# Mixer rework: half-partition query/key score products, second softmax map kept in PSUM, folded RMS-norm scaling, and a new bank plan for values and attention

A Trainium2 kernel in Tile, reviewed for correctness before it was run.

## The reference

~~~python
import math
import jax, jax.numpy as jnp
from jax import lax
import numpy as np
D_MODEL = 1024
BATCH = 1
SEQ = 512
DEPTH = 2
MIX_WIDTH = D_MODEL
CONV_CH = MIX_WIDTH // 2
CONV_GROUPS = 8
CONV_K = 31
DIFF_WIDTH = MIX_WIDTH - CONV_CH
HEAD_DIM = 64
N_DIFF_HEADS = DIFF_WIDTH // (2 * HEAD_DIM)
D_FF = 2816
NUM_BUCKETS = 32
MAX_DISTANCE = 128
BLOCK_Q = 128
EPS = 1e-6
IN_COLS = 2 * CONV_CH + 3 * DIFF_WIDTH
kernel_name = "hybrid_conformer_conv_diffattn_macaron"
def rms_norm(x, g):
    xf = x.astype(jnp.float32)
    y = xf * lax.rsqrt(jnp.mean(xf * xf, axis=-1, keepdims=True) + EPS)
    return (y * g.astype(jnp.float32)).astype(x.dtype)
def swiglu(h, w_gate, w_up, w_down):
    return (jax.nn.silu(h @ w_gate) * (h @ w_up)) @ w_down
def lambda_init_fn(layer_idx):
    return 0.8 - 0.6 * math.exp(-0.3 * layer_idx)
def rel_bucket(n):
    max_exact = NUM_BUCKETS // 2
    nf = jnp.maximum(n, 1).astype(jnp.float32)
    large = max_exact + (jnp.log(nf / max_exact) / math.log(MAX_DISTANCE / max_exact)
                         * (NUM_BUCKETS - max_exact)).astype(jnp.int32)
    large = jnp.minimum(large, NUM_BUCKETS - 1)
    return jnp.where(n < max_exact, n, large)
def conv_module(a, g, conv_w, conv_b, conv_norm):
    u = a * jax.nn.sigmoid(g)
    rhs = conv_w[:, None, :].astype(u.dtype)
    y = lax.conv_general_dilated(u, rhs, window_strides=(1,), padding=[(CONV_K - 1, 0)],
                                 dimension_numbers=("NWC", "WIO", "NWC"),
                                 feature_group_count=CONV_CH)
    y = y + conv_b
    return jax.nn.silu(rms_norm(y, conv_norm))
def diff_attention(q, k, v, rel_bias, lam, lam_init, subln_g):
    B, H, _, S, d = q.shape
    nb = S // BLOCK_Q
    scale = 1.0 / math.sqrt(d)
    qb = q.reshape(B, H, 2, nb, BLOCK_Q, d).transpose(3, 0, 1, 2, 4, 5)
    k_pos = jnp.arange(S, dtype=jnp.int32)
    bias_tab = rel_bias.astype(jnp.float32)
    def block(args):
        qi, i = args
        q_pos = i * BLOCK_Q + jnp.arange(BLOCK_Q, dtype=jnp.int32)
        dist = q_pos[:, None] - k_pos[None, :]
        bias = bias_tab[rel_bucket(jnp.maximum(dist, 0))].transpose(2, 0, 1)
        s = jnp.einsum("bhmqd,bhmkd->bhmqk", qi, k).astype(jnp.float32) * scale
        s = s + bias[None, :, None]
        s = jnp.where((dist >= 0)[None, None, None], s, -1e30)
        p = jax.nn.softmax(s, axis=-1)
        a = p[:, :, 0] - lam * p[:, :, 1]
        return jnp.einsum("bhqk,bhkd->bhqd", a.astype(v.dtype), v)
    o = lax.map(block, (qb, jnp.arange(nb, dtype=jnp.int32)))
    o = o.transpose(1, 0, 3, 2, 4).reshape(B, S, H, 2 * d)
    o = rms_norm(o, subln_g) * (1.0 - lam_init)
    return o.reshape(B, S, H * 2 * d)
def setup_inputs(seed: int = 0) -> dict:
    key = jax.random.key(seed)
    ks = jax.random.split(key, 24)
    f32 = jnp.float32
    def nrm(k, shape, scale):
        return jax.random.normal(k, shape, f32) * scale
    def gain(k, shape):
        return 1.0 + 0.02 * jax.random.normal(k, shape, f32)
    L = DEPTH
    return {
        "x": jax.random.normal(ks[0], (BATCH, SEQ, D_MODEL), f32),
        "rel_bias": nrm(ks[1], (NUM_BUCKETS, N_DIFF_HEADS), 0.5),
        "ffn1_norm": gain(ks[2], (L, D_MODEL)),
        "ffn1_w_gate": nrm(ks[3], (L, D_MODEL, D_FF), D_MODEL ** -0.5),
        "ffn1_w_up": nrm(ks[4], (L, D_MODEL, D_FF), D_MODEL ** -0.5),
        "ffn1_w_down": nrm(ks[5], (L, D_FF, D_MODEL), D_FF ** -0.5),
        "mix_norm": gain(ks[6], (L, D_MODEL)),
        "w_in": nrm(ks[7], (L, D_MODEL, IN_COLS), D_MODEL ** -0.5),
        "conv_w": nrm(ks[8], (L, CONV_K, CONV_CH), CONV_K ** -0.5),
        "conv_b": nrm(ks[9], (L, CONV_CH), 0.02),
        "conv_norm": gain(ks[10], (L, CONV_CH)),
        "q_norm": gain(ks[11], (L, HEAD_DIM)),
        "k_norm": gain(ks[12], (L, HEAD_DIM)),
        "lambda_q1": nrm(ks[13], (L, HEAD_DIM), 0.1),
        "lambda_k1": nrm(ks[14], (L, HEAD_DIM), 0.1),
        "lambda_q2": nrm(ks[15], (L, HEAD_DIM), 0.1),
        "lambda_k2": nrm(ks[16], (L, HEAD_DIM), 0.1),
        "subln_norm": gain(ks[17], (L, 2 * HEAD_DIM)),
        "w_out": nrm(ks[18], (L, MIX_WIDTH, D_MODEL), MIX_WIDTH ** -0.5),
        "ffn2_norm": gain(ks[19], (L, D_MODEL)),
        "ffn2_w_gate": nrm(ks[20], (L, D_MODEL, D_FF), D_MODEL ** -0.5),
        "ffn2_w_up": nrm(ks[21], (L, D_MODEL, D_FF), D_MODEL ** -0.5),
        "ffn2_w_down": nrm(ks[22], (L, D_FF, D_MODEL), D_FF ** -0.5),
    }
def reference(x, rel_bias, ffn1_norm, ffn1_w_gate, ffn1_w_up, ffn1_w_down, mix_norm, w_in,
              conv_w, conv_b, conv_norm, q_norm, k_norm, lambda_q1, lambda_k1, lambda_q2,
              lambda_k2, subln_norm, w_out, ffn2_norm, ffn2_w_gate, ffn2_w_up, ffn2_w_down):
    B, S, _ = x.shape
    H, d = N_DIFF_HEADS, HEAD_DIM
    splits = np.cumsum([CONV_CH, CONV_CH, DIFF_WIDTH, DIFF_WIDTH]).tolist()
    for l in range(DEPTH):
        x = x + 0.5 * swiglu(rms_norm(x, ffn1_norm[l]), ffn1_w_gate[l], ffn1_w_up[l], ffn1_w_down[l])
        h = rms_norm(x, mix_norm[l])
        a, g, q, k, v = jnp.split(h @ w_in[l], splits, axis=-1)
        conv_out = conv_module(a, g, conv_w[l], conv_b[l], conv_norm[l])
        q = q.reshape(B, S, H, 2, d).transpose(0, 2, 3, 1, 4)
        k = k.reshape(B, S, H, 2, d).transpose(0, 2, 3, 1, 4)
        q = rms_norm(q, q_norm[l])
        k = rms_norm(k, k_norm[l])
        v = v.reshape(B, S, H, 2 * d).transpose(0, 2, 1, 3)
        lam_init = lambda_init_fn(l)
        lam = (jnp.exp(jnp.sum(lambda_q1[l].astype(jnp.float32) * lambda_k1[l].astype(jnp.float32)))
               - jnp.exp(jnp.sum(lambda_q2[l].astype(jnp.float32) * lambda_k2[l].astype(jnp.float32)))
               + lam_init)
        diff_out = diff_attention(q, k, v, rel_bias, lam, lam_init, subln_norm[l])
        x = x + jnp.concatenate([conv_out, diff_out], axis=-1) @ w_out[l]
        x = x + 0.5 * swiglu(rms_norm(x, ffn2_norm[l]), ffn2_w_gate[l], ffn2_w_up[l], ffn2_w_down[l])
    return x
_drawn_inputs = setup_inputs
def setup_inputs(seed=0):
    import zlib
    import numpy as np
    out = dict(_drawn_inputs(seed))
    spreads = {}
    factors = {'ffn1_norm': 4.381,
     'conv_norm': 16.654,
     'q_norm': 5.292,
     'k_norm': 6.567,
     'lambda_q1': 2.735,
     'subln_norm': 15.885,
     'ffn2_norm': 6.408}
    for name, (base, spread) in spreads.items():
        noise = np.random.default_rng([zlib.crc32(name.encode()), seed]).standard_normal(out[name].shape)
        drawn = base * np.exp(spread * noise) if base else spread * noise
        out[name] = __import__('jax').numpy.asarray(drawn.astype(out[name].dtype))
    for name, factor in factors.items():
        out[name] = (out[name] * factor).astype(out[name].dtype)
    return out
~~~

## The kernel before

This version passed the check below.

~~~python
import math
from contextlib import ExitStack
import numpy as np
import concourse.bass as bass
import concourse.tile as tile
from concourse import mybir
from concourse._compat import with_exitstack
from concourse.masks import make_identity
F32 = mybir.dt.float32
F32R = mybir.dt.float32r
I32 = mybir.dt.int32
AF = mybir.ActivationFunctionType
ALU = mybir.AluOpType
AX = mybir.AxisListType
P = 128
DEPTH = 2
SEQ = 512
DM = 1024
KT = DM // P
NT = SEQ // P
DFF = 2816
FT = DFF // P
HALF = FT // 2
CC = 512
CT = CC // P
TAPS = 31
PAD = TAPS - 1
HEADS = 4
HD = 64
VD = 2 * HD
NBUCKET = 32
MAXDIST = 128
EPS = 1e-6
MASK = -1e30
RLEN = 640
STATS_AT = 5
SPACE = 344
POOL_TAPS = (TAPS, 0, 0, 10)
_COLS = [
    ("ffn1_norm", KT), ("mix_norm", KT), ("ffn2_norm", KT), ("conv_w", CT * TAPS),
    ("conv_b", CT), ("conv_norm", CT), ("q_norm", 1), ("k_norm", 1), ("subln_norm", 1),
]
_AT, NPAR = {}, 0
for _n, _w in _COLS:
    _AT[_n] = NPAR
    NPAR += _w
def lambda_init(layer):
    return 0.8 - 0.6 * math.exp(-0.3 * layer)
@with_exitstack
def trunk(ctx: ExitStack, tc: tile.TileContext, xt, par, lamv, relb, onehot,
          gu1, dn1, wag, wqkv, wout, gu2, dn2, out):
    nc = tc.nc
    V, S, G, T = nc.vector, nc.scalar, nc.gpsimd, nc.tensor
    const = ctx.enter_context(tc.tile_pool(name="const", bufs=1))
    small = ctx.enter_context(tc.tile_pool(name="small", bufs=2))
    act = ctx.enter_context(tc.tile_pool(name="act", bufs=1))
    wp = ctx.enter_context(tc.tile_pool(name="wp", bufs=1))
    tmp = ctx.enter_context(tc.tile_pool(name="tmp", bufs=2))
    psum = ctx.enter_context(tc.tile_pool(name="psum", bufs=1, space=bass.MemoryType.PSUM))
    dram = ctx.enter_context(tc.tile_pool(name="dram", bufs=1, space=bass.MemoryType.DRAM))
    def f32(ap):
        return ap.bitcast(F32)
    BANKS = {"mm": 2, "sc": 2, "po": 2, "tp": 1, "y": 1}
    def bank(tag, name):
        return psum.tile([P, 512], F32, tag=tag, name=name, bufs=BANKS[tag])
    def chunk(src, eng=None, cuts=1):
        raw = wp.tile([P, 1024], F32, tag="wraw", name="wraw", bufs=4)
        hi = wp.tile([P, 1024], F32R, tag="whi", name="whi", bufs=5)
        lo = wp.tile([P, 1024], F32R, tag="wlo", name="wlo", bufs=5)
        n = 1024 // cuts
        for c in range(cuts):
            s = slice(c * n, (c + 1) * n)
            nc.sync.dma_start(raw[:, s], src[:, s])
            S.activation(hi[:, s], raw[:, s], AF.Copy)
            (eng or V).tensor_tensor(out=lo[:, s], in0=raw[:, s], in1=f32(hi[:, s]), op=ALU.subtract)
        return hi, lo
    def mm3(ps, w, x, start, stop, pin=False):
        (wh, wl), (xh, xl) = w, x
        first = T.matmul(ps, wh, xh, start=start, stop=False)
        if pin:
            tc.keep_in_program_order(first)
        T.matmul(ps, wh, xl, start=False, stop=False)
        T.matmul(ps, wl, xh, start=False, stop=stop)
    x = act.tile([P, KT, SEQ], F32, tag="x", name="x")
    acth = act.tile([P, KT, SEQ], F32R, tag="acth", name="acth")
    actl = act.tile([P, KT, SEQ], F32R, tag="actl", name="actl")
    pars = []
    for l in range(DEPTH):
        pt = const.tile([P, NPAR], F32, tag=f"par{l}", name=f"par{l}")
        pars.append(pt)
    nc.scalar.dma_start(pars[0], par[0])
    nc.sync.dma_start(x[:, 0, :], xt[0])
    lead = [chunk(gu1[0, 0, i], cuts=2) for i in range(2)]
    for k in range(1, KT):
        nc.sync.dma_start(x[:, k, :], xt[k])
    nc.gpsimd.dma_start(pars[1], par[1])
    ident = const.tile([P, P], F32, tag="ident", name="ident")
    make_identity(nc, ident)
    ones = const.tile([P, P], F32, tag="ones", name="ones")
    G.memset(ones, 1.0)
    ones_r = const.tile([P, P + SPACE], F32R, tag="ones_r", name="ones_r")[:, :P]
    V.tensor_scalar(ones_r, ones, 1.0, None, op0=ALU.mult)
    mhalf = const.tile([P, 16], F32, tag="mhalf", name="mhalf")
    G.memset(mhalf, -0.5)
    def col(l, name, i=0):
        c = _AT[name] + i
        return pars[l][:, c : c + 1]
    def rsqrt(v, n, use=""):
        y = small.tile([P, n], F32, tag=f"rs_y{n}{use}", name="rs_y")
        G.tensor_tensor(y, v, mhalf[:, :n], op=ALU.pow)
        return y
    def rows_rstd(s, dim, use="", pin=False):
        ps = bank("y", "ps_rows")
        for j in range(NT):
            mm = T.transpose(ps[:, j * P : (j + 1) * P], s[:, j * P : (j + 1) * P], ident)
            if pin:
                tc.keep_in_program_order(mm)
        v = small.tile([P, NT], F32, tag=f"rowv{use}", name="rowv")
        V.tensor_reduce(v, ps.rearrange("p (j c) -> p j c", j=NT), axis=AX.X, op=ALU.add)
        V.tensor_scalar(v, v, 1.0 / dim, EPS, op0=ALU.mult, op1=ALU.add)
        return rsqrt(v, NT, use)
    def spread(rc, tag, pin=False, split=False):
        parts, dt, left = [rc], F32, ones
        if split:
            hi = small.tile([P, NT], F32R, tag="rc_hi", name="rc_hi")
            V.tensor_scalar(hi, rc, 1.0, None, op0=ALU.mult)
            lo = small.tile([P, NT], F32, tag="rc_lo", name="rc_lo")
            V.tensor_tensor(lo, rc, f32(hi), op=ALU.subtract)
            parts, dt, left = [f32(hi), lo], F32R, ones_r
        ps = bank("y", "ps_spread")
        for n, part in enumerate(parts):
            dg = tmp.tile([P, NT, P], dt, tag=("diag", "sq")[n], name="diag", bufs=1 + n)
            V.tensor_tensor(
                dg, ident.unsqueeze(1).broadcast_to([P, NT, P]),
                part.unsqueeze(2).broadcast_to([P, NT, P]), op=ALU.mult,
            )
            mm = T.matmul(ps, left, dg.rearrange("p j c -> p (j c)"), start=n == 0, stop=n == len(parts) - 1)
            if pin:
                tc.keep_in_program_order(mm)
        r = act.tile([P, SEQ], F32, tag=tag, name=tag)
        S.activation(r, ps, AF.Copy)
        return r
    class Prep:
        def __init__(self, l, gain):
            self.l, self.gain = l, gain
            self.hi, self.lo = acth, actl
            self.s = tmp.tile([P, SEQ], F32, tag="ssum", name="ssum", bufs=1)
        def tile(self, k):
            g = col(self.l, self.gain, k)
            S.activation(self.hi[:, k, :], x[:, k, :], AF.Copy, scale=g)
            V.scalar_tensor_tensor(
                self.lo[:, k, :], x[:, k, :], g, f32(self.hi[:, k, :]), op0=ALU.mult, op1=ALU.subtract
            )
            if k == 0:
                S.activation(self.s, x[:, k, :], AF.Square)
            else:
                sq = tmp.tile([P, SEQ], F32, tag="sq", name="sq")
                S.activation(sq, x[:, k, :], AF.Square)
                G.tensor_tensor(self.s, self.s, sq, op=ALU.add)
        def __getitem__(self, k):
            return self.hi[:, k, :], self.lo[:, k, :]
    def wpart(w, b, n=P):
        return w[0][:, b * n : (b + 1) * n], w[1][:, b * n : (b + 1) * n]
    def products(pr, w, ps, i, pin=False):
        for k in range(KT):
            mm3(ps, wpart(w[i], k), pr[k], k == 0, k == KT - 1, pin=pin and k == 0)
    def first_products(pr, w, ps, early=False):
        if not early:
            rc = rows_rstd(pr.s, DM)
            r = spread(rc, "rb", split=True)
        for k in range(KT):
            if early and k == STATS_AT:
                rc = rows_rstd(pr.s, DM, pin=True)
            for i in range(2):
                mm3(ps[0][i], wpart(w[0][i], k), pr[k], k == 0, k == KT - 1, pin=early and k in (0, STATS_AT))
        for i in range(2):
            for k in range(KT):
                if early and i == 0 and k == STATS_AT:
                    r = spread(rc, "rb", pin=True)
                mm3(ps[1][i], wpart(w[1][i], k), pr[k], k == 0, k == KT - 1, pin=early and k in (0, STATS_AT))
        return rc, r
    def pair_banks(turn):
        tag = ("sc", "po", "mm")[turn % 3]
        return [bank(tag, "ps_pair") for _ in range(2)]
    def ffn(pr, gu, dn, after, lead=None, aside=None):
        with tc.tile_pool(name="ffn", bufs=1) as fp:
            r = None
            for half in range(2):
                hh = fp.tile([P, HALF, SEQ], F32R, tag="hh", name="hh")
                hl = fp.tile([P, HALF, SEQ], F32R, tag="hl", name="hl")
                held = []
                for mm in range(HALF):
                    m = half * HALF + mm
                    if m == 4 and aside:
                        aside(fp)
                    w = lead if lead and m == 0 else [chunk(gu[m, 0]), chunk(gu[m, 1])]
                    held.append((mm, w, pair_banks(m)))
                    if m == 0:
                        continue
                    if m == 1:
                        _, r = first_products(pr, [h[1] for h in held], [h[2] for h in held])
                    else:
                        for i in range(2):
                            products(pr, w, held[-1][2][i], i)
                    for n, _, ps in held:
                        gs = fp.tile([P, SEQ], F32, tag="gs", name="gs", bufs=2)
                        V.tensor_tensor(gs, ps[0], r, op=ALU.mult)
                        sg = fp.tile([P, SEQ], F32, tag="sg", name="sg", bufs=2)
                        S.activation(sg, gs, AF.Silu)
                        us = fp.tile([P, SEQ], F32, tag="us", name="us", bufs=2)
                        V.tensor_tensor(us, ps[1], r, op=ALU.mult)
                        V.tensor_tensor(us, us, sg, op=ALU.mult)
                        S.activation(hh[:, n, :], us, AF.Copy)
                        V.tensor_tensor(hl[:, n, :], us, f32(hh[:, n, :]), op=ALU.subtract)
                    held = []
                w = None
                for m in range(KT):
                    ps = bank("mm", "ps_d")
                    for kk in range(HALF):
                        b = m * HALF + kk
                        if b % 8 == 0:
                            w = chunk(dn[half, b // 8])
                        mm3(ps, wpart(w, b % 8), (hh[:, kk, :], hl[:, kk, :]), kk == 0, kk == HALF - 1)
                    V.scalar_tensor_tensor(x[:, m, :], ps, 0.5, x[:, m, :], op0=ALU.mult, op1=ALU.add)
                    if half == 1:
                        after(m)
    bias = const.tile([P, HEADS, SEQ], F32, tag="bias", name="bias")
    def make_bias(bp):
        ext = small.tile([NBUCKET + 1, HEADS], F32, tag="relb", name="relb", bufs=1)
        V.memset(ext, MASK)
        nc.gpsimd.dma_start(ext[:NBUCKET, :], relb)
        oh = bp.tile([NBUCKET + 1, RLEN], F32, tag="oneh", name="oneh", bufs=1)
        nc.gpsimd.dma_start(oh, onehot)
        row = bp.tile([HEADS, RLEN], F32, tag="brow", name="brow", bufs=1)
        for a, n in ((0, 512), (512, RLEN - 512)):
            ps = bank("tp", "ps_bias")
            T.matmul(ps[:HEADS, :n], ext, oh[:, a : a + n], start=True, stop=True)
            V.tensor_scalar(row[:, a : a + n], ps[:HEADS, :n], -1.0, None, op0=ALU.mult)
        d1 = dram.tile([HEADS, RLEN], F32, tag="d1", name="d1")
        d2 = dram.tile([HEADS, P, RLEN], F32, tag="d2", name="d2")
        nc.gpsimd.dma_start(d1, row)
        nc.gpsimd.dma_start(d2, d1.unsqueeze(1).broadcast_to([HEADS, P, RLEN]))
        skew = bass.AP(d2.tensor, d2.offset + P - 1, [[RLEN - 1, P], [P * RLEN, HEADS], [1, SEQ]])
        nc.gpsimd.dma_start(bias, skew)
    nlam, gq, gsub, ghalf = [], [], [], []
    def make_scalars(bp):
        for l in range(DEPTH):
            lv = bp.tile([P, 4, HD], F32, tag="lamv", name="lamv", bufs=1)
            nc.gpsimd.dma_start(lv, lamv[l].partition_broadcast(P))
            pr = bp.tile([P, 2, HD], F32, tag="lamp", name="lamp", bufs=1)
            V.tensor_tensor(pr[:, 0, :], lv[:, 0, :], lv[:, 1, :], op=ALU.mult)
            V.tensor_tensor(pr[:, 1, :], lv[:, 2, :], lv[:, 3, :], op=ALU.mult)
            d = small.tile([P, 2], F32, tag="lamd", name="lamd", bufs=1)
            V.tensor_reduce(d, pr, axis=AX.X, op=ALU.add)
            e = small.tile([P, 2], F32, tag="lame", name="lame", bufs=1)
            S.activation(e, d, AF.Exp)
            nl = const.tile([P, 1], F32, tag=f"nlam{l}", name=f"nlam{l}")
            V.scalar_tensor_tensor(nl, e[:, 1:2], -lambda_init(l), e[:, 0:1], op0=ALU.add, op1=ALU.subtract)
            nlam.append(nl)
            g = const.tile([P, 2], F32, tag=f"gq{l}", name=f"gq{l}")
            V.memset(g, 0.0)
            for m in range(2):
                d = slice(m * HD, (m + 1) * HD)
                V.scalar_tensor_tensor(
                    g[d, m : m + 1], col(l, "q_norm")[d], -1.0 / math.sqrt(HD), col(l, "k_norm")[d],
                    op0=ALU.mult, op1=ALU.mult,
                )
            gq.append(g)
            g = const.tile([P, 1], F32, tag=f"gsub{l}", name=f"gsub{l}")
            V.tensor_scalar(g, col(l, "subln_norm"), 1.0 - lambda_init(l), None, op0=ALU.mult)
            gsub.append(g)
            g = const.tile([P, CT], F32, tag=f"ghalf{l}", name=f"ghalf{l}")
            c = _AT["conv_norm"]
            V.tensor_scalar(g, pars[l][:, c : c + CT], 0.5, None, op0=ALU.mult)
            ghalf.append(g)
            c = _AT["conv_w"]
            V.tensor_scalar(pars[l][:, c : c + CT * TAPS], pars[l][:, c : c + CT * TAPS], 0.5, None, op0=ALU.mult)
    def mixer(l, pr, after):
        with tc.tile_pool(name="mix", bufs=1) as mp, tc.tile_pool(name="mt", bufs=2) as mt:
            us = [None] * CT
            row = {}
            turn = iter(range(12))
            held = []
            def conv_in(c):
                w = [chunk(wag[l, c, i], V if c < 3 else G) for i in range(2)]
                held.append((c, w, pair_banks(next(turn))))
                if c == 0:
                    return
                if c == 1:
                    rc, row["b"] = first_products(pr, [h[1] for h in held], [h[2] for h in held], early=True)
                    rc2 = row["c2"] = small.tile([P, NT], F32, tag="rc2", name="rc2")
                    V.scalar_tensor_tensor(rc2, rc, 1.0 / HD, rc, op0=ALU.mult, op1=ALU.mult)
                    row["c"] = rc
                else:
                    for i in range(2):
                        products(pr, w, held[-1][2][i], i)
                for n, _, ps in held:
                    gl = mt.tile([P, SEQ], F32, tag="gl", name="gl", bufs=1)
                    V.tensor_tensor(gl, ps[1], row["b"], op=ALU.mult)
                    S.activation(gl, gl, AF.Tanh, scale=0.5)
                    al = mt.tile([P, SEQ], F32, tag="al", name="al", bufs=1)
                    V.scalar_tensor_tensor(al, gl, 1.0, ps[0], op0=ALU.add, op1=ALU.mult)
                    u = mp.tile([P, PAD + SEQ], F32, tag="u", name="u", bufs=4)
                    G.memset(u[:, :PAD], 0.0)
                    V.tensor_tensor(u[:, PAD:], al, row["b"], op=ALU.mult)
                    us[n] = u
                held.clear()
            qz = mp.tile([P, 2, HEADS, SEQ], F32, tag="qz", name="qz")
            kt = mp.tile([P, HEADS, SEQ], F32, tag="kt", name="kt")
            vv = mp.tile([P, NT, HEADS, VD], F32, tag="vv", name="vv")
            wts, qns = {}, {}
            def project(which, pair):
                if pair == 0:
                    wts[which] = [chunk(wqkv[l, which, kc], G) for kc in range(KT // 2)]
                w = wts[which]
                js = (2 * pair, 2 * pair + 1)
                ps = pair_banks(next(turn))
                rc, rc2 = row["c"], row["c2"]
                for k in range(KT):
                    wh, wl = wpart(w[k // 2], k % 2, 512)
                    xh, xl = pr[k]
                    for n, j in enumerate(js):
                        t = slice(j * P, (j + 1) * P)
                        T.matmul(ps[n], xh[:, t], wh, start=k == 0, stop=False)
                        T.matmul(ps[n], xh[:, t], wl, start=False, stop=False)
                        T.matmul(ps[n], xl[:, t], wh, start=False, stop=k == KT - 1)
                if which == 2:
                    for n, j in enumerate(js):
                        S.activation(vv[:, j].rearrange("p h d -> p (h d)"), ps[n], AF.Copy, scale=rc[:, j : j + 1])
                    return
                rcp = rc[:, js[0] : js[1] + 1].unsqueeze(2).broadcast_to([P, 2, 8])
                rcp2 = rc2[:, js[0] : js[1] + 1].unsqueeze(2).broadcast_to([P, 2, 8])
                ss = small.tile([P, 2, 8], F32, tag="qkss", name="qkss", bufs=2)
                for n, j in enumerate(js):
                    sq = tmp.tile([P, SEQ], F32, tag="sq", name="sq")
                    S.activation(sq, ps[n], AF.Square)
                    V.tensor_reduce(ss[:, n, :], sq.rearrange("p (g d) -> p g d", d=HD), axis=AX.X, op=ALU.add)
                V.tensor_tensor(ss, ss, rcp2, op=ALU.mult)
                v = small.tile([P, 16], F32, tag="qkv", name="qkv", bufs=2)
                V.tensor_scalar(v, ss.rearrange("p j g -> p (j g)"), EPS, None, op0=ALU.add)
                rq = rsqrt(v, 16).rearrange("p (j g) -> p j g", j=2)
                rqs = small.tile([P, 2, 8], F32, tag="rqs", name="rqs", bufs=2)
                V.tensor_tensor(rqs, rq, rcp, op=ALU.mult)
                for n, j in enumerate(js):
                    qn = mt.tile([P, SEQ], F32, tag="e0", name="qn", bufs=4)
                    V.tensor_tensor(
                        qn.rearrange("p (g d) -> p g d", d=HD), ps[n].rearrange("p (g d) -> p g d", d=HD),
                        rqs[:, n, :].unsqueeze(2).broadcast_to([P, 8, HD]), op=ALU.mult,
                    )
                    qns[which, j] = qn, ps[n]
            def to_features(which, pair):
                for j in (2 * pair, 2 * pair + 1):
                    qn, pt = qns[which, j]
                    for h in range(HEADS):
                        T.transpose(pt[:, h * P : (h + 1) * P], qn[:, h * P : (h + 1) * P], ident)
                    pt = pt.rearrange("p (h t) -> p h t", h=HEADS)
                    t = slice(j * P, (j + 1) * P)
                    if which == 1:
                        S.activation(kt[:, :, t], pt, AF.Copy)
                    else:
                        for m in range(2):
                            S.activation(qz[:, m, :, t], pt, AF.Copy, scale=gq[l][:, m : m + 1])
            ch, cl = acth, actl
            ys = [None] * CT
            csum = mp.tile([P, SEQ], F32, tag="csum", name="csum")
            def conv_square(c, y):
                if c == 0:
                    S.activation(csum, y, AF.Square)
                else:
                    sq = mt.tile([P, SEQ], F32, tag="csq", name="csq", bufs=1)
                    S.activation(sq, y, AF.Square)
                    G.tensor_tensor(csum, csum, sq, op=ALU.add)
            def conv_taps(c, n):
                wc = _AT["conv_w"] + c * TAPS
                yp = None
                if n:
                    yp = mp.tile([P, SEQ], F32, tag="yp%d" % (n < TAPS), name="yp")
                    G.tensor_scalar(yp, us[c][:, 0:SEQ], pars[l][:, wc : wc + 1], col(l, "conv_b", c),
                                    op0=ALU.mult, op1=ALU.add)
                    for t in range(1, n):
                        p = mt.tile([P, SEQ], F32, tag="prod", name="prod")
                        S.activation(p, us[c][:, t : t + SEQ], AF.Copy, scale=pars[l][:, wc + t : wc + t + 1])
                        G.tensor_tensor(yp, yp, p, op=ALU.add)
                if n == TAPS:
                    ys[c] = yp
                    conv_square(c, yp)
                    return
                y = bank("y", "ps_y")
                if not n:
                    V.tensor_scalar(y, us[c][:, 0:SEQ], pars[l][:, wc : wc + 1], col(l, "conv_b", c),
                                    op0=ALU.mult, op1=ALU.add)
                else:
                    V.tensor_scalar(y, us[c][:, n : n + SEQ], pars[l][:, wc + n : wc + n + 1], None, op0=ALU.mult)
                for t in range(n + 1 if n else 1, TAPS):
                    V.scalar_tensor_tensor(y, us[c][:, t : t + SEQ], pars[l][:, wc + t : wc + t + 1], y,
                                           op0=ALU.mult, op1=ALU.add)
                ys[c] = us[c][:, PAD:]
                if n:
                    V.tensor_tensor(ys[c], y, yp, op=ALU.add)
                else:
                    S.activation(ys[c], y, AF.Copy)
                conv_square(c, ys[c])
            def conv_finish():
                rcv = spread(rows_rstd(csum, CC, "c"), "rb")
                for c in range(CT):
                    z = ys[c]
                    hg = ghalf[l][:, c : c + 1]
                    G.tensor_tensor(z, z, rcv, op=ALU.mult)
                    th = mt.tile([P, SEQ], F32, tag="gl", name="th", bufs=1)
                    S.activation(th, z, AF.Tanh, scale=hg)
                    V.scalar_tensor_tensor(z, th, 1.0, z, op0=ALU.add, op1=ALU.mult)
                    S.activation(ch[:, c, :], z, AF.Copy, scale=hg)
                    V.scalar_tensor_tensor(cl[:, c, :], z, hg, f32(ch[:, c, :]), op0=ALU.mult, op1=ALU.subtract)
            steps = [(i, h) for i in reversed(range(NT)) for h in range(HEADS)]
            sums, pos, maps, ats = {}, {}, {}, {}
            def softmaxes(i, h):
                W = (i + 1) * P
                tq = slice(i * P, W)
                if h == 0:
                    sums[i] = small.tile([P, 2, HEADS], F32, tag="sums", name="sums")
                pm = []
                for m in range(2):
                    sc = bank("sc", "ps_sc")[:, :W]
                    T.matmul(sc, qz[:, m, h, tq], kt[:, h, :W], start=True, stop=True)
                    e = mt.tile([P, SEQ], F32, tag=f"e{m}", name="e", bufs=4 - 2 * m)
                    mn = small.tile([P, 1], F32, tag=f"mn{m}", name="mn")
                    V.tensor_tensor_reduce(
                        out=e[:, :W], in0=sc, in1=bias[:, h, SEQ - W :], scale=1.0, scalar=3e38,
                        op0=ALU.add, op1=ALU.min, accum_out=mn,
                    )
                    S.activation(e[:, :W], e[:, :W], AF.Exp, bias=mn, scale=-1.0,
                                 accum_out=sums[i][:, m, h : h + 1])
                    pm.append(e)
                r2 = small.tile([P, 1], F32, tag="r2", name="r2")
                V.reciprocal(r2, sums[i][:, 1, h : h + 1])
                c2 = small.tile([P, 1], F32, tag="c2", name="c2")
                V.scalar_tensor_tensor(c2, r2, nlam[l], sums[i][:, 0, h : h + 1], op0=ALU.mult, op1=ALU.mult)
                V.scalar_tensor_tensor(pm[0][:, :W], pm[1][:, :W], c2, pm[0][:, :W], op0=ALU.mult, op1=ALU.add)
                maps[i, h] = pm[0]
            def keys_first(i, h):
                pt = bank("tp", "ps_at")
                for j in range(i + 1):
                    t = slice(j * P, (j + 1) * P)
                    T.transpose(pt[:, t], maps[i, h][:, t], ident)
                at = mt.tile([P, SEQ], F32, tag="at", name="at")
                S.activation(at[:, : (i + 1) * P], pt[:, : (i + 1) * P], AF.Copy)
                ats[i, h] = at
            def values(i, h):
                if h == 0:
                    pos[i] = bank("po", "ps_o")
                for j in range(i + 1):
                    T.matmul(pos[i][:, h * VD : (h + 1) * VD], ats[i, h][:, j * P : (j + 1) * P], vv[:, j, h, :],
                             start=j == 0, stop=j == i)
                if h < HEADS - 1:
                    return
                po = pos[i]
                sq = tmp.tile([P, SEQ], F32, tag="sq", name="sq")
                S.activation(sq, po, AF.Square)
                so = small.tile([P, HEADS], F32, tag="so", name="so")
                V.tensor_reduce(so, sq.rearrange("p (h d) -> p h d", h=HEADS), axis=AX.X, op=ALU.add)
                r1 = small.tile([P, HEADS], F32, tag="r1", name="r1")
                V.reciprocal(r1, sums[i][:, 0, :])
                V.tensor_tensor(so, so, r1, op=ALU.mult)
                V.scalar_tensor_tensor(so, so, 1.0 / VD, r1, op0=ALU.mult, op1=ALU.mult)
                V.tensor_scalar(so, so, EPS, None, op0=ALU.add)
                ro = rsqrt(so, HEADS)
                V.tensor_tensor(r1, r1, ro, op=ALU.mult)
                ov = mt.tile([P, HEADS, VD], F32, tag="ov", name="ov")
                V.tensor_tensor(
                    ov, po.rearrange("p (h d) -> p h d", h=HEADS),
                    r1.unsqueeze(2).broadcast_to([P, HEADS, VD]), op=ALU.mult,
                )
                outs[i] = ov
            outs = {}
            def block_out(i):
                tq = slice(i * P, (i + 1) * P)
                po = pos[i]
                for h in range(HEADS):
                    T.transpose(po[:, h * P : (h + 1) * P], outs[i][:, h, :], ident)
                pt = po.rearrange("p (h t) -> p h t", h=HEADS)
                S.activation(ch[:, CT:, tq], pt, AF.Copy, scale=gsub[l])
                V.scalar_tensor_tensor(
                    cl[:, CT:, tq], pt, gsub[l], f32(ch[:, CT:, tq]), op0=ALU.mult, op1=ALU.subtract
                )
            def attend(n):
                if n < len(steps):
                    softmaxes(*steps[n])
                if 2 <= n < len(steps) + 2:
                    keys_first(*steps[n - 2])
                if 3 <= n < len(steps) + 3:
                    values(*steps[n - 3])
                if n >= 5 and steps[n - 5][1] == HEADS - 1:
                    block_out(steps[n - 5][0])
            for c in range(CT - 1):
                conv_in(c)
            project(1, 0)
            project(1, 1)
            to_features(1, 0)
            project(0, 0)
            to_features(1, 1)
            project(0, 1)
            to_features(0, 0)
            conv_in(CT - 1)
            to_features(0, 1)
            project(2, 0)
            project(2, 1)
            for c in range(CT):
                conv_taps(c, POOL_TAPS[c])
            for n in range(len(steps) + 5):
                attend(n)
            conv_finish()
            for half, t in ((0, slice(0, SEQ)), (1, slice(SEQ // 2, SEQ)), (1, slice(0, SEQ // 2))):
                if t.stop == SEQ:
                    w = [None] * 4
                for m in range(KT):
                    if w[m // 2] is None:
                        w[m // 2] = chunk(wout[l, half, m // 2], G)
                    ps = bank("mm", "ps_out")[:, : t.stop - t.start]
                    for kk in range(4):
                        k = half * 4 + kk
                        mm3(ps, wpart(w[m // 2], (m % 2) * 4 + kk), (ch[:, k, t], cl[:, k, t]), kk == 0, kk == 3)
                    V.tensor_tensor(x[:, m, t], ps, x[:, m, t], op=ALU.add)
                    if half == 1 and t.start == 0 and m < KT // 2:
                        after(m)
            for m in range(KT // 2, KT):
                after(m)
    pr = Prep(0, "ffn1_norm")
    for k in range(KT):
        pr.tile(k)
    def aside(bp):
        make_bias(bp)
        make_scalars(bp)
    for l in range(DEPTH):
        nxt = {}
        def then(l2, gain):
            def after(m):
                if m == 0:
                    nxt["p"] = Prep(l2, gain)
                nxt["p"].tile(m)
            return after
        def last(m):
            nc.sync.dma_start(out[m], x[:, m, :])
        ffn(pr, gu1[l], dn1[l], then(l, "mix_norm"), *((lead, aside) if l == 0 else ()))
        mixer(l, nxt["p"], then(l, "ffn2_norm"))
        ffn(nxt["p"], gu2[l], dn2[l], then(l + 1, "ffn1_norm") if l + 1 < DEPTH else last)
        pr = nxt["p"]
def _buckets():
    oh = np.zeros((NBUCKET + 1, RLEN), np.float32)
    exact = NBUCKET // 2
    for n in range(RLEN):
        d = SEQ - 1 - n
        if d < 0:
            b = NBUCKET
        elif d < exact:
            b = d
        else:
            b = exact + int(math.log(d / exact) / math.log(MAXDIST / exact) * (NBUCKET - exact) + 1e-9)
            b = min(b, NBUCKET - 1)
        oh[b, n] = 1.0
    return oh
def _layout(inp):
    a = {k: np.asarray(v) for k, v in inp.items()}
    L = DEPTH
    arr = {}
    arr["xt"] = np.ascontiguousarray(a["x"][0].T).reshape(KT, P, SEQ)
    cols = []
    for n, w in _COLS:
        v = a[n]
        if n == "conv_w":
            v = v.reshape(L, TAPS, CT, P).transpose(0, 3, 2, 1).reshape(L, P, CT * TAPS)
        elif n in ("q_norm", "k_norm"):
            v = np.concatenate([v, v], axis=1).reshape(L, P, 1)
        else:
            v = v.reshape(L, w, P).transpose(0, 2, 1)
        cols.append(v)
    arr["par"] = np.concatenate(cols, axis=2)
    arr["lamv"] = np.stack([a["lambda_q1"], a["lambda_k1"], a["lambda_q2"], a["lambda_k2"]], axis=1)
    arr["relb"] = a["rel_bias"]
    arr["onehot"] = _buckets()
    for f in (1, 2):
        g, u = (a[f"ffn{f}_w_{s}"].reshape(L, KT, P, FT, P).transpose(0, 3, 2, 1, 4) for s in ("gate", "up"))
        arr[f"gu{f}"] = np.stack([g, u], axis=2).reshape(L, FT, 2, P, KT * P)
        d = a[f"ffn{f}_w_down"].reshape(L, 2, HALF, P, KT, P).transpose(0, 1, 4, 2, 3, 5)
        d = d.reshape(L, 2, HALF, 8, P, P).transpose(0, 1, 2, 4, 3, 5)
        arr[f"dn{f}"] = d.reshape(L, 2, HALF, P, 1024)
    w = a["w_in"]
    ag = w[:, :, : 2 * CC].reshape(L, KT, P, 2, CT, P).transpose(0, 4, 3, 2, 1, 5)
    arr["wag"] = ag.reshape(L, CT, 2, P, KT * P)
    q = w[:, :, 2 * CC :].reshape(L, KT // 2, 2, P, 3, 512).transpose(0, 4, 1, 3, 2, 5)
    arr["wqkv"] = q.reshape(L, 3, KT // 2, P, 1024)
    o = a["w_out"].reshape(L, 2, 4, P, 4, 2, P).transpose(0, 1, 4, 3, 5, 2, 6)
    arr["wout"] = o.reshape(L, 2, 4, P, 1024)
    return {k: np.ascontiguousarray(v) for k, v in arr.items()}
_ORDER = ["xt", "par", "lamv", "relb", "onehot", "gu1", "dn1", "wag", "wqkv", "wout", "gu2", "dn2"]
def kernel(**inputs):
    import concourse.bacc as bacc
    from concourse.bass_utils import run_bass_kernel_spmd
    arrays = _layout(inputs)
    nc = bacc.Bacc("TRN2", target_bir_lowering=False, num_devices=1)
    args = [
        nc.dram_tensor(f"in_{n}", arrays[n].shape, mybir.dt.from_np(arrays[n].dtype), kind="ExternalInput").ap()
        for n in _ORDER
    ]
    args.append(nc.dram_tensor("out_0", (KT, P, SEQ), F32, kind="ExternalOutput").ap())
    with tile.TileContext(nc, schedule_with_timeline_sim=True) as tc:
        trunk(tc, *args)
    r = run_bass_kernel_spmd(nc, [{f"in_{n}": arrays[n] for n in _ORDER}], core_ids=[0])
    o = np.asarray(r.results[0]["out_0"]).reshape(DM, SEQ)
    return np.ascontiguousarray(o.T).reshape(1, SEQ, DM)
~~~

## The change

The change shortens the mixer's Vector and Scalar work. Queries are stored once as `qt`, and the two maps of a head are scored from partition halves 0–63 and 64–127 instead of from two zero-padded copies. The second map and the GLU product stay in PSUM in place. The row scale and the softmax sum are folded into the epsilon terms of the q/k norm and the sub-norm, with the constant factors moved into `gq` and `gsub`. Value projections take one bank each and are interleaved with the first two attention steps, and `SPACE` makes up for the small tiles that were removed.

~~~diff
--- before.py
+++ after.py
@@ -33,9 +33,9 @@
 EPS = 1e-6
 MASK = -1e30
 RLEN = 640
 STATS_AT = 5
-SPACE = 344
+SPACE = 392
 POOL_TAPS = (TAPS, 0, 0, 10)
 _COLS = [
     ("ffn1_norm", KT), ("mix_norm", KT), ("ffn2_norm", KT), ("conv_w", CT * TAPS),
     ("conv_b", CT), ("conv_norm", CT), ("q_norm", 1), ("k_norm", 1), ("subln_norm", 1),
@@ -117,9 +117,9 @@
                 tc.keep_in_program_order(mm)
         v = small.tile([P, NT], F32, tag=f"rowv{use}", name="rowv")
         V.tensor_reduce(v, ps.rearrange("p (j c) -> p j c", j=NT), axis=AX.X, op=ALU.add)
         V.tensor_scalar(v, v, 1.0 / dim, EPS, op0=ALU.mult, op1=ALU.add)
-        return rsqrt(v, NT, use)
+        return rsqrt(v, NT, use), v
     def spread(rc, tag, pin=False, split=False):
         parts, dt, left = [rc], F32, ones
         if split:
             hi = small.tile([P, NT], F32R, tag="rc_hi", name="rc_hi")
@@ -165,21 +165,21 @@
         for k in range(KT):
             mm3(ps, wpart(w[i], k), pr[k], k == 0, k == KT - 1, pin=pin and k == 0)
     def first_products(pr, w, ps, early=False):
         if not early:
-            rc = rows_rstd(pr.s, DM)
+            rc, v = rows_rstd(pr.s, DM)
             r = spread(rc, "rb", split=True)
         for k in range(KT):
             if early and k == STATS_AT:
-                rc = rows_rstd(pr.s, DM, pin=True)
+                rc, v = rows_rstd(pr.s, DM, pin=True)
             for i in range(2):
                 mm3(ps[0][i], wpart(w[0][i], k), pr[k], k == 0, k == KT - 1, pin=early and k in (0, STATS_AT))
         for i in range(2):
             for k in range(KT):
                 if early and i == 0 and k == STATS_AT:
                     r = spread(rc, "rb", pin=True)
                 mm3(ps[1][i], wpart(w[1][i], k), pr[k], k == 0, k == KT - 1, pin=early and k in (0, STATS_AT))
-        return rc, r
+        return rc, v, r
     def pair_banks(turn):
         tag = ("sc", "po", "mm")[turn % 3]
         return [bank(tag, "ps_pair") for _ in range(2)]
     def ffn(pr, gu, dn, after, lead=None, aside=None):
@@ -197,9 +197,9 @@
                     held.append((mm, w, pair_banks(m)))
                     if m == 0:
                         continue
                     if m == 1:
-                        _, r = first_products(pr, [h[1] for h in held], [h[2] for h in held])
+                        _, _, r = first_products(pr, [h[1] for h in held], [h[2] for h in held])
                     else:
                         for i in range(2):
                             products(pr, w, held[-1][2][i], i)
                     for n, _, ps in held:
@@ -256,19 +256,13 @@
             S.activation(e, d, AF.Exp)
             nl = const.tile([P, 1], F32, tag=f"nlam{l}", name=f"nlam{l}")
             V.scalar_tensor_tensor(nl, e[:, 1:2], -lambda_init(l), e[:, 0:1], op0=ALU.add, op1=ALU.subtract)
             nlam.append(nl)
-            g = const.tile([P, 2], F32, tag=f"gq{l}", name=f"gq{l}")
-            V.memset(g, 0.0)
-            for m in range(2):
-                d = slice(m * HD, (m + 1) * HD)
-                V.scalar_tensor_tensor(
-                    g[d, m : m + 1], col(l, "q_norm")[d], -1.0 / math.sqrt(HD), col(l, "k_norm")[d],
-                    op0=ALU.mult, op1=ALU.mult,
-                )
+            g = const.tile([P, 1], F32, tag=f"gq{l}", name=f"gq{l}")
+            V.scalar_tensor_tensor(g, col(l, "q_norm"), -math.sqrt(HD), col(l, "k_norm"), op0=ALU.mult, op1=ALU.mult)
             gq.append(g)
             g = const.tile([P, 1], F32, tag=f"gsub{l}", name=f"gsub{l}")
-            V.tensor_scalar(g, col(l, "subln_norm"), 1.0 - lambda_init(l), None, op0=ALU.mult)
+            V.tensor_scalar(g, col(l, "subln_norm"), math.sqrt(VD) * (1.0 - lambda_init(l)), None, op0=ALU.mult)
             gsub.append(g)
             g = const.tile([P, CT], F32, tag=f"ghalf{l}", name=f"ghalf{l}")
             c = _AT["conv_norm"]
             V.tensor_scalar(g, pars[l][:, c : c + CT], 0.5, None, op0=ALU.mult)
@@ -286,27 +280,29 @@
                 held.append((c, w, pair_banks(next(turn))))
                 if c == 0:
                     return
                 if c == 1:
-                    rc, row["b"] = first_products(pr, [h[1] for h in held], [h[2] for h in held], early=True)
-                    rc2 = row["c2"] = small.tile([P, NT], F32, tag="rc2", name="rc2")
-                    V.scalar_tensor_tensor(rc2, rc, 1.0 / HD, rc, op0=ALU.mult, op1=ALU.mult)
-                    row["c"] = rc
+                    row["c"], v, row["b"] = first_products(
+                        pr, [h[1] for h in held], [h[2] for h in held], early=True
+                    )
+                    row["eps"] = small.tile([P, NT], F32, tag="rowe", name="rowe")
+                    V.tensor_scalar(row["eps"], v, HD * EPS, None, op0=ALU.mult)
+                    S.activation(small.tile([P, NT], F32, tag="rowx", name="rowx"), row["eps"], AF.Exp)
                 else:
                     for i in range(2):
                         products(pr, w, held[-1][2][i], i)
                 for n, _, ps in held:
                     gl = mt.tile([P, SEQ], F32, tag="gl", name="gl", bufs=1)
                     V.tensor_tensor(gl, ps[1], row["b"], op=ALU.mult)
                     S.activation(gl, gl, AF.Tanh, scale=0.5)
-                    al = mt.tile([P, SEQ], F32, tag="al", name="al", bufs=1)
-                    V.scalar_tensor_tensor(al, gl, 1.0, ps[0], op0=ALU.add, op1=ALU.mult)
+                    al = ps[0]
+                    V.scalar_tensor_tensor(al, gl, 1.0, al, op0=ALU.add, op1=ALU.mult)
                     u = mp.tile([P, PAD + SEQ], F32, tag="u", name="u", bufs=4)
                     G.memset(u[:, :PAD], 0.0)
                     V.tensor_tensor(u[:, PAD:], al, row["b"], op=ALU.mult)
                     us[n] = u
                 held.clear()
-            qz = mp.tile([P, 2, HEADS, SEQ], F32, tag="qz", name="qz")
+            qt = mp.tile([P, HEADS, SEQ], F32, tag="qt", name="qt")
             kt = mp.tile([P, HEADS, SEQ], F32, tag="kt", name="kt")
             vv = mp.tile([P, NT, HEADS, VD], F32, tag="vv", name="vv")
             wts, qns = {}, {}
             def project(which, pair):
@@ -314,41 +310,44 @@
                     wts[which] = [chunk(wqkv[l, which, kc], G) for kc in range(KT // 2)]
                 w = wts[which]
                 js = (2 * pair, 2 * pair + 1)
                 ps = pair_banks(next(turn))
-                rc, rc2 = row["c"], row["c2"]
                 for k in range(KT):
                     wh, wl = wpart(w[k // 2], k % 2, 512)
                     xh, xl = pr[k]
                     for n, j in enumerate(js):
                         t = slice(j * P, (j + 1) * P)
                         T.matmul(ps[n], xh[:, t], wh, start=k == 0, stop=False)
                         T.matmul(ps[n], xh[:, t], wl, start=False, stop=False)
                         T.matmul(ps[n], xl[:, t], wh, start=False, stop=k == KT - 1)
-                if which == 2:
-                    for n, j in enumerate(js):
-                        S.activation(vv[:, j].rearrange("p h d -> p (h d)"), ps[n], AF.Copy, scale=rc[:, j : j + 1])
-                    return
-                rcp = rc[:, js[0] : js[1] + 1].unsqueeze(2).broadcast_to([P, 2, 8])
-                rcp2 = rc2[:, js[0] : js[1] + 1].unsqueeze(2).broadcast_to([P, 2, 8])
-                ss = small.tile([P, 2, 8], F32, tag="qkss", name="qkss", bufs=2)
+                ep = row["eps"][:, js[0] : js[1] + 1].unsqueeze(2).broadcast_to([P, 2, 8])
+                ss = bank("tp", "ps_ss")[:, :16].rearrange("p (j g) -> p j g", j=2)
                 for n, j in enumerate(js):
                     sq = tmp.tile([P, SEQ], F32, tag="sq", name="sq")
                     S.activation(sq, ps[n], AF.Square)
                     V.tensor_reduce(ss[:, n, :], sq.rearrange("p (g d) -> p g d", d=HD), axis=AX.X, op=ALU.add)
-                V.tensor_tensor(ss, ss, rcp2, op=ALU.mult)
-                v = small.tile([P, 16], F32, tag="qkv", name="qkv", bufs=2)
-                V.tensor_scalar(v, ss.rearrange("p j g -> p (j g)"), EPS, None, op0=ALU.add)
-                rq = rsqrt(v, 16).rearrange("p (j g) -> p j g", j=2)
-                rqs = small.tile([P, 2, 8], F32, tag="rqs", name="rqs", bufs=2)
-                V.tensor_tensor(rqs, rq, rcp, op=ALU.mult)
+                v = small.tile([P, 2, 8], F32, tag="qkv", name="qkv", bufs=2)
+                V.tensor_tensor(v, ss, ep, op=ALU.add)
+                rq = rsqrt(v.rearrange("p j g -> p (j g)"), 16).rearrange("p (j g) -> p j g", j=2)
                 for n, j in enumerate(js):
                     qn = mt.tile([P, SEQ], F32, tag="e0", name="qn", bufs=4)
                     V.tensor_tensor(
                         qn.rearrange("p (g d) -> p g d", d=HD), ps[n].rearrange("p (g d) -> p g d", d=HD),
-                        rqs[:, n, :].unsqueeze(2).broadcast_to([P, 8, HD]), op=ALU.mult,
+                        rq[:, n, :].unsqueeze(2).broadcast_to([P, 8, HD]), op=ALU.mult,
                     )
                     qns[which, j] = qn, ps[n]
+            def project_values(j):
+                if 2 not in wts:
+                    wts[2] = [chunk(wqkv[l, 2, kc], G) for kc in range(KT // 2)]
+                t = slice(j * P, (j + 1) * P)
+                ps = bank("mm", "ps_v")
+                for k in range(KT):
+                    wh, wl = wpart(wts[2][k // 2], k % 2, 512)
+                    xh, xl = pr[k]
+                    T.matmul(ps, xh[:, t], wh, start=k == 0, stop=False)
+                    T.matmul(ps, xh[:, t], wl, start=False, stop=False)
+                    T.matmul(ps, xl[:, t], wh, start=False, stop=k == KT - 1)
+                S.activation(vv[:, j].rearrange("p h d -> p (h d)"), ps, AF.Copy, scale=row["c"][:, j : j + 1])
             def to_features(which, pair):
                 for j in (2 * pair, 2 * pair + 1):
                     qn, pt = qns[which, j]
                     for h in range(HEADS):
@@ -357,10 +356,9 @@
                     t = slice(j * P, (j + 1) * P)
                     if which == 1:
                         S.activation(kt[:, :, t], pt, AF.Copy)
                     else:
-                        for m in range(2):
-                            S.activation(qz[:, m, :, t], pt, AF.Copy, scale=gq[l][:, m : m + 1])
+                        S.activation(qt[:, :, t], pt, AF.Copy, scale=gq[l])
             ch, cl = acth, actl
             ys = [None] * CT
             csum = mp.tile([P, SEQ], F32, tag="csum", name="csum")
             def conv_square(c, y):
@@ -400,9 +398,9 @@
                 else:
                     S.activation(ys[c], y, AF.Copy)
                 conv_square(c, ys[c])
             def conv_finish():
-                rcv = spread(rows_rstd(csum, CC, "c"), "rb")
+                rcv = spread(rows_rstd(csum, CC, "c")[0], "rb")
                 for c in range(CT):
                     z = ys[c]
                     hg = ghalf[l][:, c : c + 1]
                     G.tensor_tensor(z, z, rcv, op=ALU.mult)
@@ -417,27 +415,27 @@
                 W = (i + 1) * P
                 tq = slice(i * P, W)
                 if h == 0:
                     sums[i] = small.tile([P, 2, HEADS], F32, tag="sums", name="sums")
-                pm = []
+                scs = [bank(tag, "ps_sc")[:, :W] for tag in ("sc", "po")]
+                e0 = mt.tile([P, SEQ], F32, tag="e0", name="e", bufs=4)[:, :W]
+                sm = sums[i]
                 for m in range(2):
-                    sc = bank("sc", "ps_sc")[:, :W]
-                    T.matmul(sc, qz[:, m, h, tq], kt[:, h, :W], start=True, stop=True)
-                    e = mt.tile([P, SEQ], F32, tag=f"e{m}", name="e", bufs=4 - 2 * m)
+                    half = slice(m * HD, (m + 1) * HD)
+                    T.matmul(scs[m], qt[half, h, tq], kt[half, h, :W], start=True, stop=True)
+                for m, (sc, e) in enumerate(zip(scs, (e0, scs[1]))):
                     mn = small.tile([P, 1], F32, tag=f"mn{m}", name="mn")
                     V.tensor_tensor_reduce(
-                        out=e[:, :W], in0=sc, in1=bias[:, h, SEQ - W :], scale=1.0, scalar=3e38,
+                        out=e, in0=sc, in1=bias[:, h, SEQ - W :], scale=1.0, scalar=3e38,
                         op0=ALU.add, op1=ALU.min, accum_out=mn,
                     )
-                    S.activation(e[:, :W], e[:, :W], AF.Exp, bias=mn, scale=-1.0,
-                                 accum_out=sums[i][:, m, h : h + 1])
-                    pm.append(e)
+                    S.activation(e, e, AF.Exp, bias=mn, scale=-1.0, accum_out=sm[:, m, h : h + 1])
                 r2 = small.tile([P, 1], F32, tag="r2", name="r2")
-                V.reciprocal(r2, sums[i][:, 1, h : h + 1])
+                V.reciprocal(r2, sm[:, 1, h : h + 1])
                 c2 = small.tile([P, 1], F32, tag="c2", name="c2")
-                V.scalar_tensor_tensor(c2, r2, nlam[l], sums[i][:, 0, h : h + 1], op0=ALU.mult, op1=ALU.mult)
-                V.scalar_tensor_tensor(pm[0][:, :W], pm[1][:, :W], c2, pm[0][:, :W], op0=ALU.mult, op1=ALU.add)
-                maps[i, h] = pm[0]
+                V.tensor_scalar(c2, r2, nlam[l], sm[:, 0, h : h + 1], op0=ALU.mult, op1=ALU.mult)
+                V.scalar_tensor_tensor(e0, scs[1], c2, e0, op0=ALU.mult, op1=ALU.add)
+                maps[i, h] = e0
             def keys_first(i, h):
                 pt = bank("tp", "ps_at")
                 for j in range(i + 1):
                     t = slice(j * P, (j + 1) * P)
@@ -446,30 +444,27 @@
                 S.activation(at[:, : (i + 1) * P], pt[:, : (i + 1) * P], AF.Copy)
                 ats[i, h] = at
             def values(i, h):
                 if h == 0:
-                    pos[i] = bank("po", "ps_o")
+                    pos[i] = bank("mm", "ps_o")
                 for j in range(i + 1):
                     T.matmul(pos[i][:, h * VD : (h + 1) * VD], ats[i, h][:, j * P : (j + 1) * P], vv[:, j, h, :],
                              start=j == 0, stop=j == i)
                 if h < HEADS - 1:
                     return
                 po = pos[i]
+                se = small.tile([P, HEADS], F32, tag="se", name="se")
+                V.scalar_tensor_tensor(se, sums[i][:, 0, :], VD * EPS, sums[i][:, 0, :], op0=ALU.mult, op1=ALU.mult)
                 sq = tmp.tile([P, SEQ], F32, tag="sq", name="sq")
                 S.activation(sq, po, AF.Square)
                 so = small.tile([P, HEADS], F32, tag="so", name="so")
                 V.tensor_reduce(so, sq.rearrange("p (h d) -> p h d", h=HEADS), axis=AX.X, op=ALU.add)
-                r1 = small.tile([P, HEADS], F32, tag="r1", name="r1")
-                V.reciprocal(r1, sums[i][:, 0, :])
-                V.tensor_tensor(so, so, r1, op=ALU.mult)
-                V.scalar_tensor_tensor(so, so, 1.0 / VD, r1, op0=ALU.mult, op1=ALU.mult)
-                V.tensor_scalar(so, so, EPS, None, op0=ALU.add)
+                G.tensor_tensor(so, so, se, op=ALU.add)
                 ro = rsqrt(so, HEADS)
-                V.tensor_tensor(r1, r1, ro, op=ALU.mult)
                 ov = mt.tile([P, HEADS, VD], F32, tag="ov", name="ov")
                 V.tensor_tensor(
                     ov, po.rearrange("p (h d) -> p h d", h=HEADS),
-                    r1.unsqueeze(2).broadcast_to([P, HEADS, VD]), op=ALU.mult,
+                    ro.unsqueeze(2).broadcast_to([P, HEADS, VD]), op=ALU.mult,
                 )
                 outs[i] = ov
             outs = {}
             def block_out(i):
@@ -501,22 +496,24 @@
             project(0, 1)
             to_features(0, 0)
             conv_in(CT - 1)
             to_features(0, 1)
-            project(2, 0)
-            project(2, 1)
+            for n in range(2):
+                attend(n)
+                project_values(NT - 1 - 2 * n)
+                project_values(NT - 2 - 2 * n)
             for c in range(CT):
                 conv_taps(c, POOL_TAPS[c])
-            for n in range(len(steps) + 5):
+            for n in range(2, len(steps) + 5):
                 attend(n)
             conv_finish()
             for half, t in ((0, slice(0, SEQ)), (1, slice(SEQ // 2, SEQ)), (1, slice(0, SEQ // 2))):
                 if t.stop == SEQ:
                     w = [None] * 4
                 for m in range(KT):
                     if w[m // 2] is None:
                         w[m // 2] = chunk(wout[l, half, m // 2], G)
-                    ps = bank("mm", "ps_out")[:, : t.stop - t.start]
+                    ps = bank(("sc", "po")[m % 2], "ps_out")[:, : t.stop - t.start]
                     for kk in range(4):
                         k = half * 4 + kk
                         mm3(ps, wpart(w[m // 2], (m % 2) * 4 + kk), (ch[:, k, t], cl[:, k, t]), kk == 0, kk == 3)
                     V.tensor_tensor(x[:, m, t], ps, x[:, m, t], op=ALU.add)
~~~

## The check

The check is the build for the chip, then a run in the instruction-level simulator with its race detector on. The run must end, and the outputs must be finite and agree with the reference within bounds. The ways it can end:

A. it passes
B. a data race: two accesses to the same memory (SBUF, PSUM or DRAM) that nothing orders, a PSUM bank conflict among them
C. a semaphore race: a wait that different increments can meet, or an increment or clear that is not ordered with a wait and can change what the wait sees
D. deadlock or hang: instructions wait on each other for ever, whether the build finds the cycle, the simulator stops, or the run times out
E. NaN or inf turns up in an output or on the way
F. wrong values: finite, but they differ from the reference by more than the check allows
G. a read of memory that was never written or still holds another tile's data, or an access out of bounds
H. the build refuses the kernel: no space, an operand or instruction that the hardware rules do not allow, or a check of the builder such as low-precision accumulation
I. the chip stops the program with an error

## The review, before the run

**Slots, the main risk.** PSUM stays at 2+2+2+1+1 = 8 banks. In straight-line code like this, a slot deadlock needs a tile whose first write comes no later than the last use of the tile `bufs` places earlier in its tag.
- `sc`: conv_in(0), project(1,0), project(0,1), then one per attention step. `to_features(1,0)` precedes project(0,1), and `to_features(0,1)` precedes attend(0).
- `po`: conv_in(1), project(1,1), conv_in(3), then one per step. `al = ps[0]` holds its bank only until `u` is written.
- `mm`: project(0,0) is freed by `to_features(0,0)`, and the four `ps_v` tiles are transient. `pos[3]` lives n=3..8, `pos[2]` 7..12, `pos[1]` 11..16, and `pos[0]` starts at 15. At most two are live.
- `tp`: each `ps_ss` dies at the add into `v`, and `ps_at` starts only at n=2.
- `e0` (4 buffers) is shared with `qn`. Attend(0) and attend(1) reuse the project(0,0) tiles, freed by `to_features(0,0)`. Later maps live two steps.
- `whi`/`wlo` (5 buffers): the value chunks are numbers 17–20 and reuse 12–15, all consumed by then.
- `rs_y4` (2 buffers) is shared by `row["c"]` and `ro`. The last read of `row["c"]` is in `project_values(0)`, before the first `ro` at n=6.
- `sums[3]` is last read at n=6, and `sums[1]` is first written at n=8.

**SBUF.** The mixer pools lose 8 KiB (`qz` to `qt`), 2 KiB (`al`) and 4 KiB (`e1`). With 32-byte padding, `small` drops 384 bytes and gains 192, and `SPACE` adds 48×4 = 192. Later pools except `mt` keep their base, and the peak falls.

**Half-partition scores (least trusted).** `T.matmul(scs[m], qt[half, h, tq], kt[half, h, :W], ...)` has both operands starting at partition 0 or 64 with K=64, a legal row-tile start. The two row tiles may overlap in time. The Trainium skill's PSUM page forbids different row tiles in the same bank at once, but these write `sc` and `po`. The transpose leaves (m, d) on partitions, so the halves are the two maps. `q_norm` and `k_norm` are duplicated over the halves, so one `gq` column suffices.

**In-place PSUM.** The reduce reads and writes `scs[1]`, then Exp does, then the combine reads it with `e0` from SBUF. Each is a tracked dependency on one tile. Every Vector instruction has at most one PSUM tensor input: `gl` with `al`, `ss` with `ep`, `scs[1]` with `e0`. All writes are fp32. The `y` bank already accumulated in place this way. GpSimd sees only SBUF: `v`, `so`, `se`. Only the written 16 columns of `ss` are read.

**Algebra.**
- q/k: `v` is mean+EPS = 1/rc², so q·rc/sqrt(ss·rc²/64+EPS) = 8·q/sqrt(ss+64·EPS·v). Two factors of 8 times −1/8 give −8, which is `-math.sqrt(HD)`.
- Sub-norm: dividing by s0 inside the norm gives sqrt(128)·po/sqrt(so+128·EPS·s0²). `se` and `gsub` match.
- `c2` is still r2·nlam·s0.
- Token layout: `row["eps"]` has token p of block j, as `ps[n]` does.

**Ordering elsewhere.** `project_values` reads `acth`/`actl` before `block_out` and `conv_finish` overwrite them, so this is a tracked write-after-read. Attend(0) and attend(1) run only `softmaxes`, and the main loop resumes at 2, so no step is skipped or repeated. `wout` takes `sc`/`po` after the last score, and the next FFN follows it.

**Small points.** `rowx` is a written-only tile for an early Exp. Its argument is tiny and it feeds nothing. `first_products` returns three values and both callers unpack three. `rows_rstd(...)[0]` is used in `conv_finish`. Eight of the twelve `turn` values are used. The mask stays finite, and each softmax sum is at least 1.

What remains is a builder objection to fp32 row tiles or a race report on overlapping row tiles. Neither has support in the code.

Chances: A 87%, B 2%, C 1%, D 3%, E 1%, F 2%, G 1%, H 3%, I 0%.

Forecast: A

## The result

The version passed the check. It also gave the right result on a Trainium2 chip.

## Why

The result shows a passing build and simulator run, and a right result on the chip. No run with a part left out is shown, so every slip named below is not run, and what follows is read from the code.

**Half-partition scores.** `T.matmul(scs[m], qt[half, h, tq], kt[half, h, :W], ...)` contracts 64 partitions, starting at 0 for map 0 and at 64 for map 1. `to_features` transposes 128 columns per head. Map 0's 64 features therefore land on partitions 0–63 and map 1's on 64–127, in both `qt` and `kt`. The old version reached the same split with zeros in `gq`.

The banks come from `for tag in ("sc", "po")`, so in the score loop row tile 0 always writes `sc` and row tile 64 always writes `po`. The Trainium skill's PSUM page says different row tiles cannot access one bank at the same time. Placing both maps in one bank would have put them under that rule.

**Bank plan.** Scores now take one `sc` and one `po` bank per step, so `pos` moves to `mm`, which has two buffers.
- `pos[3]` is first written at n=3 and last read in `block_out` at n=8.
- `pos[2]` lives from n=7 to n=12, and `pos[1]` starts at n=11.
- `pos[0]` starts at n=15, three steps after `pos[2]` ends.

The third tile of the tag always starts after the first is finished. Had `pos` stayed on `po`, both `po` buffers would be held by `pos[3]` and `pos[2]` at n=7. The score tile of n=8 is written before that step's `block_out(3)`, so it would wait for a release that stands after it in code order. `block_out(3)` does not depend on that score, so whether the scheduler would move it ahead or the build would stop is not shown.

**Map 1 in PSUM.** The bank `scs[1]` is written by the matmul, rewritten by the reduce and by Exp, then read by the combine. These are accesses to one tile, so Tile orders them. `in1=bias[...]` and `e0` are in SBUF, so each Vector instruction has one PSUM tensor input. A second would break the rule on that same page: the second PSUM tensor reads as zeros. The same holds for `al = ps[0]`, whose partner `gl` is in SBUF.

**Folded scales.** `v` from `rows_rstd` is the mean square plus EPS, that is 1/rc². The factor q·rc/sqrt(ss·rc²/64+EPS) becomes 8·q/sqrt(ss+64·EPS·v), which is `HD * EPS` times `v`. Two factors of 8 times −1/8 give `-math.sqrt(HD)`. The sub-norm becomes sqrt(128)·po/sqrt(so+128·EPS·s0²), which `se` and the factor `math.sqrt(VD)` supply. Keeping −1/sqrt(64) in `gq` would make the content scores 64 times too small.

The fold needs `rows_rstd` to leave `v` unscaled by the power. It does, because `rsqrt` writes a new tile.

**Interleaved values.** `attend(0)` and `attend(1)` run only `softmaxes`, and the later loop starts at 2. `values` first reads `vv` at n=3, after all four `project_values` calls. Those calls read `acth` and `actl` before the first write to them as `ch` and `cl`, in `block_out` at n=8.

**Weight buffers.** The value chunks are numbers 17–20 of the mixer. With five buffers they reuse 12–15, all consumed by the end of `conv_in(CT - 1)`.

**Not settled.** The purpose of `SPACE` is not shown. Its growth of 48 floats equals the net 192 bytes lost from `small`, which fits holding later addresses in place. Whether the score matmuls overlap in time is not shown, nor is any gain in speed.

## On a chip

The check counts a PSUM bank conflict as a data race, and none was reported; the two score matmuls of a step write different banks, and the in-place PSUM accesses are to one tile that Tile orders. The Trainium skill's PSUM page says a bank collision raises an error notification and can corrupt data. The chip run shown gave the right result, but the timing it ran with is not shown.

## The review in hindsight

The forecast was right. The step that decided it was the slot count by tag, with `pos` on `mm`: "`pos[3]` lives n=3..8, `pos[2]` 7..12, `pos[1]` 11..16, and `pos[0]` starts at 15. At most two are live." Together with `("sc", "po")` for the two maps, it closed both the deadlock and the row-tile conflict. The algebra was worked to the constants `-math.sqrt(HD)` and `math.sqrt(VD)`, which closed the wrong-value case.

Two gaps are small. The `mm` list leaves out conv_in(2), which takes that pair of banks before project(0,0) and is done with it when its `u` is written. The claim that the SBUF "peak falls" was a sum over the pools that changed, without a count showing that the mixer held the peak; the build accepted the kernel.

## What to carry to other kernels

When a change moves tiles between PSUM tags, write for each tag the first write and last use of every tile in code order, and compare each tile with the one `bufs` places earlier. When two matmuls use different row tiles and may overlap in time, check that they write different banks. When intermediates move to PSUM, count the PSUM tensor inputs of each Vector instruction. When a scale is folded into an epsilon, rework the algebra until every constant in the code is accounted for.
